# A change to a kernel

A Trainium2 kernel in Tile. Each change is traced through the code before it is run; then its result is given, and at the end why.

## The inputs

From the reference program:

~~~python
D_MODEL = 1024
BATCH = 1
SEQ = 512
DEPTH = 2
CTX_LEN = 256
GRID_W = 64
N_MIXERS = 3
E_BRANCH = 2 * D_MODEL
MLA_HEADS = D_MODEL // 64
MLA_NOPE = 128
MLA_ROPE = 64
MLA_V = 128
MLA_WIDTH = MLA_HEADS * MLA_V
MLA_Q_RANK = D_MODEL // 4
MLA_KV_RANK = D_MODEL // 8
MLA_SPLITS = (MLA_Q_RANK, MLA_Q_RANK + MLA_KV_RANK, MLA_Q_RANK + MLA_KV_RANK + MLA_ROPE)
MLA_IN = MLA_Q_RANK + MLA_KV_RANK + MLA_ROPE + MLA_WIDTH
ROPE_BASE = 10000.0
Q_BLOCK = 128
S5_GROUP = 16
S5_GROUPS = E_BRANCH // S5_GROUP
S5_STATE = 64
S5_CHUNK = 128
DT_MIN = 0.001
DT_MAX = 0.1
CONV_WIDTH = 31
CONV_PAD = CONV_WIDTH // 2
DEEPNORM_ALPHA = (2.0 * DEPTH) ** 0.25
DEEPNORM_BETA = (8.0 * DEPTH) ** -0.25
NORM_EPS = 1e-6
kernel_name = "hybrid_mla_s5_conformer_dit_block"
~~~

The reference program's inputs, by name, type and shape:

~~~text
x: float32 [1, 512, 1024]
c: float32 [1, 1024]
ctx: float32 [1, 256, 1024]
c_ctx: float32 [1024]
w_mod: float32 [2, 1024, 3072]
b_mod: float32 [2, 3072]
ln_g: float32 [2, 1024]
ln_b: float32 [2, 1024]
mla_w_in: float32 [1, 1024, 2496]
mla_q_norm: float32 [1, 256]
mla_kv_norm: float32 [1, 128]
mla_w_uq: float32 [1, 256, 3072]
mla_w_uk: float32 [1, 128, 16, 128]
mla_w_uv: float32 [1, 128, 16, 128]
mla_w_out: float32 [1, 2048, 1024]
s5_w_in: float32 [1, 1024, 4096]
s5_lam_re: float32 [1, 2, 128, 64]
s5_lam_im: float32 [1, 2, 128, 64]
s5_log_dt: float32 [1, 2, 128]
s5_b_re: float32 [1, 2, 128, 64, 16]
s5_b_im: float32 [1, 2, 128, 64, 16]
s5_c_re: float32 [1, 2, 128, 16, 64]
s5_c_im: float32 [1, 2, 128, 16, 64]
s5_d: float32 [1, 2048]
s5_w_glu: float32 [1, 2048, 4096]
s5_b_glu: float32 [1, 4096]
s5_w_out: float32 [1, 2048, 1024]
cv_w_in: float32 [0, 1024, 6144]
cv_dw: float32 [0, 31, 2048]
cv_dw_b: float32 [0, 2048]
cv_ln_g: float32 [0, 2048]
cv_ln_b: float32 [0, 2048]
cv_w_out: float32 [0, 2048, 1024]
~~~

## The kernel

This version passes the check below. Parts that the changes do not touch are left out, as marked.

~~~python
import itertools
from contextlib import ExitStack
import concourse.bass as bass
import concourse.tile as tile
from concourse import mybir
from concourse._compat import with_exitstack
from concourse.masks import make_identity
F32 = mybir.dt.float32
F32R = mybir.dt.float32r
I32 = mybir.dt.int32
AF = mybir.ActivationFunctionType
ALU = mybir.AluOpType
AX = mybir.AxisListType
PSUM = bass.MemoryType.PSUM
DRAM = bass.MemoryType.DRAM
P = 128
D = 1024
KC = D // P
TL, TC = 512, 256
T = TL + TC
NT = T // P
HEADS = 16
SCALE = 192.0 ** -0.5
ALPHA = 4.0 ** 0.25
EPS = 1e-6
@with_exitstack
def hybrid_mla_s5(ctx, tc, I, O):
    nc = tc.nc
    def mkpool(**k):
        return tc.tile_pool(**k) if k.get("space") == DRAM else tc.tile_pool(reuse_waits="tile", **k)
    pe, dve, act, pool, sp = nc.tensor, nc.vector, nc.scalar, nc.gpsimd, nc.sync
    def f(ap):
        return ap.bitcast(F32)
    const = ctx.enter_context(mkpool(name="const", bufs=1))
    dram = ctx.enter_context(mkpool(name="dram", bufs=1, space=DRAM))
    gvs = ctx.enter_context(ExitStack())
    gv = gvs.enter_context(mkpool(name="gv", bufs=HEADS, side="right"))
    ident = const.tile([P, P], F32, name="ident")
    make_identity(nc, ident)
    ones = const.tile([P, P], F32, name="ones")
    dve.memset(ones, 1.0)
    cT = const.tile([P, KC, 2], F32, name="cT")
    sp.dma_start(out=cT, in_=I["cT"])
    sT = const.tile([P, KC, 2], F32, name="sT")
    act.activation(sT, cT, AF.Tanh, scale=0.5)
    dve.scalar_tensor_tensor(sT, sT, 1.0, cT, op0=ALU.add, op1=ALU.mult)
    dve.tensor_scalar_mul(sT, sT, 0.5)
    bmod = const.tile([P, 2, 24], F32, name="bmod")
    pool.dma_start(out=bmod, in_=I["bmod"])
    nrm = const.tile([P, 3], F32, name="nrm")
    pool.dma_start(out=nrm, in_=I["nrm"])
    def split(hi, lo, src):
        return act.copy(hi, src).ins, dve.tensor_sub(lo, src, f(hi)).ins
    def wsplit(wp, src, n=1024):
        raw = wp.tile([P, n], F32, name="wraw", bufs=2)
        sp.dma_start(out=raw, in_=src)
        hi = wp.tile([P, n], F32R, name="whi")
        lo = wp.tile([P, n], F32R, name="wlo")
        split(hi, lo, raw)
        return hi, lo
    def half_split(src, hi, lo):
        act.activation(hi, src, AF.Copy, scale=0.5)
        dve.scalar_tensor_tensor(lo, src, 0.5, f(hi), op0=ALU.mult, op1=ALU.subtract)
        return hi, lo
    def mm3(ps, lh, ll, rh, rl, first, last):
        pe.matmul(ps, lh, rh, start=first, stop=False)
        pe.matmul(ps, lh, rl, start=False, stop=False)
        pe.matmul(ps, ll, rh, start=False, stop=last)
    LC = ((0, TL), (TL, T))
    FIRST = (0, 2, 3)
    modc, gtrow = {}, {}
    def mod_steps(blocks, wt, ps, work, n):
        mps = ps.tile([P, 512], F32, name="modps", bufs=2)
        rows = work.tile([P, 512], F32, name=f"modrow{n}", bufs=1)
        loaded = {}
        def load(kc):
            loaded[kc] = [wt()[:, :512] for _ in blocks]
            for w, (layer, c0) in zip(loaded[kc], blocks):
                sp.dma_start(out=w, in_=I["w_mod"][layer, kc * P:(kc + 1) * P, c0:c0 + 512])
        def step(kc):
            for j, w in enumerate(loaded.pop(kc)):
                pe.matmul(mps[32 * j:32 * j + 2, :], sT[:, kc, :], w, start=(kc == 0), stop=(kc == KC - 1))
            if kc == KC - 1:
                dve.memset(rows, 0.0)
                for j in range(4):
                    act.copy(rows[32 * j:32 * j + 2, :], mps[32 * j:32 * j + 2, :])
        return rows, [(lambda kc=kc: load(kc), lambda kc=kc: step(kc)) for kc in range(KC)]
    def ss_blocks(layer):
        return [(layer, 512 * j) for j in range(4)]
    GT_BLOCKS = [(layer, 2048 + 512 * j) for layer in range(2) for j in range(2)]
    def mod_ss(layer, rows, ps):
        cps = ps.tile([P, 512], F32, name="mm")[:, :32].rearrange("p (b j s) -> p b j s", j=4, s=2)
        sel = ident.rearrange("p (j x) -> p j x", x=32)[:, :, 0:2]
        for b in range(4):
            pe.matmul(cps[:, b, :, :], rows[:, P * b:P * (b + 1)], sel, start=True, stop=True)
        cps = cps.rearrange("p b j s -> p j b s")
        m = const.tile([P, 16, 2], F32, name=f"modc{layer}")
        dve.tensor_tensor(m.rearrange("p (j b) s -> p j b s", b=4), cps,
                          bmod[:, layer, 0:16].rearrange("p (j b) -> p j b", b=4).unsqueeze(3).broadcast_to([P, 4, 4, 2]),
                          op=ALU.add)
        dve.tensor_scalar_add(m[:, 8:16, :], m[:, 8:16, :], 1.0)
        modc[layer] = m
    def mod_gt(rows, work):
        for layer in range(2):
            gtrow[layer] = dram.tile([2, D], F32, name=f"gtd{layer}")
        for j, (layer, c0) in enumerate(GT_BLOCKS):
            q = slice(32 * j, 32 * j + 2)
            c = slice(c0 - 2048, c0 - 1536)
            br = work.tile([P, 512], F32, name="wmod", bufs=2)
            sp.dma_start(out=br[q, :], in_=I["bgt"][layer, c].unsqueeze(0).broadcast_to([2, 512]))
            dve.tensor_add(br[q, :], br[q, :], rows[q, :])
            sp.dma_start(out=gtrow[layer][:, c], in_=br[q, :])
    def newton_rsqrt(y, t, ms):
        act.activation(y, ms, AF.Abs_reciprocal_sqrt)
        dve.tensor_mul(t, y, y)
        dve.tensor_mul(t, t, ms)
        dve.tensor_scalar(t, t, -0.5, 1.5, op0=ALU.mult, op1=ALU.add)
        dve.tensor_mul(y, y, t)
    ws, order = {}, {}
    lo_, up_ = slice(0, 64), slice(64, 128)
    G = []
    GR, NCH = 128, 32
    lamd = dram.tile([P, 5, 3, GR], F32, name="lamd")
    pind = dram.tile([8, GR, 2, P], F32, name="pind")
    pwd = dram.tile([P, 2, 8, GR], F32, name="pwd")
    ccid = dram.tile([P, 3, GR], F32, name="ccid")
    wod = [dram.tile([P, 4, 2, P], F32, name=f"wod{i}") for i in range(NCH)]
    kd = dram.tile([GR, 16, 240], F32, name="kd")
    def s5_params(take, mm):
        def slots(k):
            return take()[:, :k * GR].rearrange("p (s g) -> p s g", g=GR)
        arena = [slots(6) for _ in range(3)]
        n = [0]
        def new():
            n[0] += 1
            return arena[n[0] // 6 % 3][:, n[0] % 6, :]
        def tt(a, b, op):
            o = new()
            dve.tensor_tensor(o, a, b, op=op)
            return o
        def ts(a, s1, op0, s2=None, op1=None):
            o = new()
            if s2 is None:
                dve.tensor_scalar(o, a, s1, None, op0=op0)
            else:
                dve.tensor_scalar(o, a, s1, s2, op0=op0, op1=op1)
            return o
        def stt(a, s, b, op0, op1):
            o = new()
            dve.scalar_tensor_tensor(o, a, s, b, op0=op0, op1=op1)
            return o
        A, S, M = ALU.add, ALU.subtract, ALU.mult
        T1, T2, keep, pk = slots(6), slots(6), slots(6), slots(6)
        def hold(i, a):
            dve.tensor_copy(T1[:, i, :], a)
            return T1[:, i, :]
        MAGIC = 12582912.0
        def rnd(a):
            return ts(a, MAGIC, A, MAGIC, S)
        def exp(x):
            x = ts(x, -104.0, ALU.max, 89.0, ALU.min)
            k = rnd(ts(x, 1.4426950408889634, M))
            r = stt(k, -0.693359375, x, M, A)
            r = stt(k, 2.12194440e-4, r, M, A)
            q = ts(r, 1.0 / 5040.0, M)
            for c in (1.0 / 720.0, 1.0 / 120.0, 1.0 / 24.0, 1.0 / 6.0, 0.5, 1.0):
                q = stt(q, c, r, A, M)
            k = ts(ts(k, 127.0, A, 0.0, ALU.max), 255.0, ALU.min, 8388608.0, M)
            ki = T2[:, 5, :].bitcast(I32)
            dve.tensor_copy(ki, k)
            return stt(q, 1.0, f(ki), A, M)
# ... lines 172 to 196 left out
        def cmul(dr, di, ar, ai, br, bi, t1, t2, eng=dve):
            eng.tensor_tensor(t1, ar, br, op=M)
            eng.tensor_tensor(t2, ai, bi, op=M)
            eng.tensor_tensor(dr, t1, t2, op=S)
            eng.tensor_tensor(t1, ar, bi, op=M)
            eng.tensor_tensor(t2, ai, br, op=M)
            eng.tensor_tensor(di, t1, t2, op=A)
        lre, lim, lbr, lbi, cr, ci = (keep[:, i, :] for i in range(6))
        dt, den = cr, T2[:, 4, :]
        sp.dma_start(out=lre, in_=I["lam"][:, 0, :])
        sp.dma_start(out=lim, in_=I["lam"][:, 1, :])
# ... lines 208 to 232 left out
        sp.dma_start(out=ccid, in_=T1[:, 1:4, :])
# ... lines 234 to 267 left out
    def s5_chunk(work, mm, c, pw, cci, half, dcol, eyek):
        gs = slice(4 * c, 4 * c + 4)
        cb = work.tile([P, 4, 2, 32], F32, name="cb", bufs=2)
        sp.dma_start(out=cb, in_=I["CB"][:, gs])
        wo = work.tile([P, 4, 2, P], F32, name="wo", bufs=2)
        t1 = work.tile([P, 4, 8, 16], F32, name="wt1", bufs=1)
        t2 = work.tile([P, 4, 8, 16], F32, name="wt2", bufs=1)
        cr, ci = (cb[:, :, r, 0:16].unsqueeze(2).broadcast_to([P, 4, 8, 16]) for r in range(2))
        pr, pi = (pw[:, r, :, gs].rearrange("p j g -> p g j").unsqueeze(3).broadcast_to([P, 4, 8, 16]) for r in range(2))
        wr, wi = (wo[:, :, r, :].rearrange("p g (j c) -> p g j c", c=16) for r in range(2))
        pool.tensor_tensor(t1, cr, pr, op=ALU.mult)
        pool.tensor_tensor(t2, ci, pi, op=ALU.mult)
        pool.tensor_tensor(wr, t1, t2, op=ALU.subtract)
        pool.tensor_tensor(t1, cr, pi, op=ALU.mult)
        pool.tensor_tensor(t2, ci, pr, op=ALU.mult)
        pool.tensor_tensor(wi, t1, t2, op=ALU.add)
        sp.dma_start(out=wod[c], in_=wo)
        b1 = work.tile([P, 4, 2, 16], F32, name="b1", bufs=1)
        b2 = work.tile([P, 4, 2, 16], F32, name="b2", bufs=1)
        bb = cb[:, :, :, 16:32]
        dve.tensor_tensor(b1, bb, cci[:, 0:2, gs].rearrange("p r g -> p g r").unsqueeze(3).broadcast_to([P, 4, 2, 16]),
                          op=ALU.mult)
        dve.tensor_tensor(b2, bb[:, :, ::-1, :], cci[:, 2, gs].unsqueeze(2).unsqueeze(3).broadcast_to([P, 4, 2, 16]),
                          op=ALU.mult)
        dve.tensor_tensor(b1, b1, b2, op=ALU.add)
        bk = work.tile([P, 4, 2, 48], F32, name="bk", bufs=1)
        dve.memset(bk[:, :, :, 32:48], 0.0)
        for d in range(2):
            act.activation(bk[:, :, :, 16 * d:16 * d + 16], b1, AF.Copy, scale=half[:, d:d + 1])
        o = mm(P)
        for r in range(2):
            for q in range(4):
                pe.matmul(o[32 * q:32 * q + 32, :], bk[:, q, r, 0:32], wo[:, q, r, :], start=(r == 0), stop=False)
        for r in range(2):
            for q in range(4):
                pe.matmul(o[32 * q:32 * q + 32, 0:16], bk[:, q, r, 16:48], wo[:, q, r, 112:128],
                          start=False, stop=(r == 1))
        ks = work.tile([P, P], F32, name="ks", bufs=2)
        act.copy(ks, o)
        dve.scalar_tensor_tensor(ks[:, 0:16], eyek, dcol[:, c:c + 1], ks[:, 0:16], op0=ALU.mult, op1=ALU.add)
        for q in range(4):
            sp.dma_start(out=kd[4 * c + q, :, 112:240], in_=ks[32 * q:32 * q + 16, :])
            sp.dma_start(out=kd[4 * c + q, :, 0:112], in_=ks[32 * q + 16:32 * q + 32, 0:112])
# ... lines 311 to 313 left out
    def win_load(c, pt, bt):
        gs = slice(4 * c, 4 * c + 4)
        sp.dma_start(out=pt, in_=pind[:, gs].rearrange("i g r x -> i (g r x)").unsqueeze(1).broadcast_to([8, 16, 1024]))
        sp.dma_start(out=bt, in_=I["Bc"][:, gs].rearrange("c g r x -> c (g r x)").unsqueeze(0).broadcast_to([8, 16, 1024]))
    def win_make(eng, pt, bt, t1, t2):
        pr, pi, br, bi = pt[:, :, 0], pt[:, :, 1], bt[:, :, 0], bt[:, :, 1]
        eng.tensor_tensor(t1, pr, br, op=ALU.mult)
        eng.tensor_tensor(t2, pi, bi, op=ALU.mult)
        eng.tensor_tensor(br, pi, br, op=ALU.mult)
        eng.tensor_tensor(bi, pr, bi, op=ALU.mult)
        eng.tensor_tensor(pr, t1, t2, op=ALU.add)
        eng.tensor_tensor(pi, br, bi, op=ALU.subtract)
    loaded = []
    def win_early(tables, scratch, engs, more):
        while stores:
            c, pt = stores.pop()
            wid[c] = dram.tile([P, 4, 2, P], F32, name=f"wid{c}")
# ... lines 331 to 339 left out
    with ExitStack() as ctx_:
        qkv = ctx_.enter_context(mkpool(name="qkv", bufs=1))
        cs = qkv.tile([P, 2, TL], F32, name="cs")
        K1 = qkv.tile([P, T], F32R, name="K1")
        K2 = qkv.tile([P, T], F32R, name="K2")
        Ch = qkv.tile([P, T], F32R, name="Ch")
        Cl = qkv.tile([P, T], F32R, name="Cl")
        Vh = qkv.tile([P, NT, P], F32R, name="Vh")
        Vl = qkv.tile([P, NT, P], F32R, name="Vl")
        Qh = [qkv.tile([P, T], F32R, name=f"Qh{i}") for i in range(2)]
        Ql = [qkv.tile([P, T], F32R, name=f"Ql{i}") for i in range(2)]
        ls = ctx_.enter_context(mkpool(name="l_s", bufs=1))
        def t768(dtype=F32):
            return ls.tile([P, T], dtype, name="t768", bufs=4)
        def t512():
            return ls.tile([P, 512], F32, name="wmod", bufs=2)
        lmm, lw = [None], [None]
        ropes, hd = {}, {}
        def qp(i):
            return ls.tile([P, 512], F32, name=f"modrow{i}")
        def turn_rows(dst, src):
            for i in range(8):
                sp.dma_start(out=dst[16 * i:16 * i + 16, :], in_=src[16 * (i ^ 1):16 * (i ^ 1) + 16, :])
        def stack(src, dst0, dst1, sl):
            act.copy(dst0[lo_, sl], src[lo_])
            act.copy(dst1[up_, sl], src[up_])
            dve.tensor_sub(dst0[up_, sl], src[lo_], f(dst0)[lo_, sl])
            dve.tensor_sub(dst1[lo_, sl], src[up_], f(dst1)[up_, sl])
        def rope_steps(hp):
            st = {}
            def load():
                raw = qp(0)[:, :256]
                sp.dma_start(out=raw, in_=I["uqr"][hp])
                st["w"] = lw[0]("whi"), lw[0]("wlo")
                split(*st["w"], raw)
                ropes[hp] = [(t768(F32R), ls.tile([P, TL], F32R, name=f"xp{e}", bufs=2))
                             for e in range(2)]
            def up(a, b):
                wh, wl = st["w"]
                o = lmm[0](b - a)
                for kc in range(2):
                    k = slice(kc * P, (kc + 1) * P)
                    mm3(o, wh[:, k], wl[:, k], Qh[kc][:, a:b], Ql[kc][:, a:b], kc == 0, kc == 1)
                return o
            def plain():
                load()
                (f0, _), (f1, _) = ropes[hp]
                st["q"], st["t"] = qp(1), qp(0)
                o = up(0, TL)
                act.copy(st["q"], o)
                turn_rows(st["t"], st["q"])
                stack(st["q"], f0, f1, slice(0, TL))
            def plain_ctx():
                (f0, _), (f1, _) = ropes[hp]
                stack(up(TL, T), f0, f1, slice(TL, T))
            def turned():
                (_, p0), (_, p1) = ropes[hp]
                q, t = st["q"], st["t"]
                dve.tensor_mul(q, q, cs[:, 0, :])
                dve.tensor_mul(t, t, cs[:, 1, :])
                dve.tensor_add(q, q, t)
                stack(q, p0, p1, slice(0, TL))
            return [plain, plain_ctx, turned]
        def abs_steps(h):
            st = hd.setdefault(h, {})
            def fold():
                wa = t512()
                sp.dma_start(out=wa, in_=I["absw"][h])
                st["u"] = ls.tile([P, P], F32R, name="uh", bufs=1), ls.tile([P, P], F32R, name="ul", bufs=1)
                split(*st["u"], wa[:, 384:512])
                st["a"] = ls.tile([P, 2, P], F32R, name="ah", bufs=1), ls.tile([P, 2, P], F32R, name="al", bufs=1)
                o = lmm[0](256).rearrange("p (a b) -> p a b", b=P)
                for i in range(2):
                    pe.matmul(o[:, i, :], wa[:, i * P:(i + 1) * P], wa[:, 256:384], start=True, stop=True)
                split(*st["a"], o)
                st["q"] = [ls.tile([P, T], F32R, name=n) for n in (("qd0", "qd1"), ("ckv", "kr"))[h % 2]]
            def absorb(a, b):
                ah, al = st["a"]
                qh, ql = st["q"]
                o = lmm[0](b - a)
                for kc in range(2):
                    mm3(o, ah[:, kc, :], al[:, kc, :], Qh[kc][:, a:b], Ql[kc][:, a:b], kc == 0, kc == 1)
                split(qh[:, a:b], ql[:, a:b], o)
            return [fold, lambda: absorb(0, TL), lambda: absorb(TL, T)]
        def prep(h):
            s = abs_steps(h)
            if h % 2 == 0:
                r = rope_steps(h // 2)
                return [[s[0], r[0]], [s[1]], [r[1], s[2]], [r[2]], []]
            return [[s[0]], [s[1]], [s[2]], [], []]
        with mkpool(name="in_h", bufs=KC) as hp, mkpool(name="in_w", bufs=3) as wp, \
                mkpool(name="in_p", bufs=6, space=PSUM) as ps:
            work = ls
            def mm(n=512):
                return ps.tile([P, 512], F32, name="mm")[:, :n]
            lmm[0], lw[0] = mm, lambda n: wp.tile([P, 1024], F32R, name=n)[:, :256]
            hh, hl, first = [], [], {}
            modc[0] = const.tile([P, 16, 2], F32, name="modc0")
            sel = work.tile([P, 2, 2], F32, name="sel")
            row1 = work.tile([P, 512], F32, name="modrow1", bufs=1)
            sTw = row1[:, 0:256].rearrange("p (k x) -> p k x", x=32)
            dve.memset(sTw, 0.0)
            dve.tensor_copy(sTw[:, :, 0:2], sT)
            i4 = ident.rearrange("p (j x) -> p j x", x=32)
            dve.tensor_add(sel, i4[:, 0:2, 0:2], i4[:, 2:4, 0:2])
            wtile = itertools.cycle(["G"] * 16 + ["qd0", "qd1", "ckv", "kr"] + ["G"] * 4)
            def mod_part(q):
                mps = ps.tile([P, 512], F32, name="modps", bufs=2)
                rows = work.tile([P, 512], F32, name="modrow0", bufs=1)[:, :256]
                for k0, k1 in ((0, 3), (3, 6), (6, 8)):
                    ws_ = []
                    for j in range(2):
                        n = next(wtile)
                        w = (gv if n == "G" else work).tile([P, T], F32, name=n)[:, :256 * (k1 - k0)].rearrange("p (k c) -> p k c", c=256)
                        c0 = 1024 * j + 256 * q
                        src = I["w_mod"][0, k0 * P:k1 * P, c0:c0 + 256]
                        sp.dma_start(out=w, in_=src.rearrange("(k p) c -> p k c", p=P))
                        ws_.append(w)
                    for kc in range(k0, k1):
                        for j in range(2):
                            g = 32 * (j + 2 * (kc % 2))
                            pe.matmul(mps[g:g + 32, :256], sTw[:, kc, :], ws_[j][:, kc - k0, :],
                                      start=(kc < 2), stop=(kc >= KC - 2))
                dve.tensor_copy(rows, mps[:, :256])
                cps = mps[:, 256:264].rearrange("p (b j s) -> p b j s", j=2, s=2)
                for b in range(2):
                    pe.matmul(cps[:, b], rows[:, P * b:P * (b + 1)], sel, start=True, stop=True)
                m = modc[0].rearrange("p (j b) s -> p j b s", b=8)[:, :, 2 * q:2 * q + 2]
                bias = bmod[:, 0, 0:16].rearrange("p (j b) -> p j b", b=8)[:, :, 2 * q:2 * q + 2]
# ... lines 469 to 472 left out
            def h_load(kc):
                xt = t768()
                last_x[0] = sp.dma_start(out=xt, in_=I["xT"][:, kc, :]).ins
                return xt
            def h_make(kc, xt):
                for s, (a, b) in enumerate(LC):
                    act.activation(xt[:, a:b], xt[:, a:b], AF.Identity, scale=modc[0][:, 8 + kc, s:s + 1],
                                   bias=modc[0][:, kc, s:s + 1])
                h1 = hp.tile([P, T], F32R, name="hh")
                h2 = hp.tile([P, T], F32R, name="hl")
                dve.tensor_copy(h1, xt)
                dve.tensor_sub(h2, xt, f(h1))
                hh.append(h1)
                hl.append(h2)
            def proj_mm(os, w, kcs, parts):
                wh, wl = w
                for o, (a, b) in zip(os, parts):
                    for kc in kcs:
                        k = slice(kc * P, (kc + 1) * P)
                        mm3(o, wh[:, k], wl[:, k], hh[kc][:, a:b], hl[kc][:, a:b], kc == 0, kc == KC - 1)
            def proj(m, parts=LC):
                if m in first:
                    return first.pop(m)
                w = wsplit(wp, I["win0"][m])
                out = [mm(b - a) for a, b in parts]
                proj_mm(out, w, range(KC), parts)
                return out
# ... lines 500 to 529 left out
            def both(dst, pss):
                for o, (a, b) in zip(pss, LC):
                    act.copy(dst[:, a:b], o)
            ckv = work.tile([P, T], F32, name="ckv", bufs=1)
            kr = work.tile([P, T], F32, name="kr", bufs=1)
# ... lines 535 to 538 left out
            for i in range(2):
                q = work.tile([P, T], F32, name=f"qd{i}", bufs=1)
# ... lines 541 to 546 left out
            def gate_w():
                if len(G) + len(wg) < HEADS:
                    wg.append(wsplit(wp, I["win0"][4 + len(G) + len(wg)]))
            def gate(m):
                w = wg.pop(0)
                G.append(gv.tile([P, T], F32, name="G"))
                gate_w()
                for a, b in LC:
                    o = mm(b - a)
                    proj_mm([o], w, range(KC), [(a, b)])
                    yield 1
                    act.activation(G[m][:, a:b], o, AF.Tanh, scale=0.5)
                    dve.scalar_tensor_tensor(G[m][:, a:b], G[m][:, a:b], 1.0, o, op0=ALU.add, op1=ALU.mult)
            gate_w()
            gate0 = gate(0)
            rms([ckv], [2], 128)
            dve.tensor_mul(kr[:, 0:TL], kr[:, 0:TL], cs[:, 0, :])
            dve.tensor_mul(tmp, tmp, cs[:, 1, :])
            dve.tensor_add(kr[:, 0:TL], kr[:, 0:TL], tmp)
            next(gate0)
            rms(qd, [0, 1], 256)
            act.copy(K1[lo_], kr[lo_])
            act.copy(K2[up_], kr[up_])
            dve.tensor_sub(K2[lo_], kr[lo_], f(K1)[lo_])
            dve.tensor_sub(K1[up_], kr[up_], f(K2)[up_])
            dve.tensor_copy(Ch, ckv)
            dve.tensor_sub(Cl, ckv, f(Ch))
            for j in range(2):
                tp = mm(384)
                for i in range(3):
                    pe.transpose(tp[:, i * P:(i + 1) * P], ckv[:, (3 * j + i) * P:(3 * j + i + 1) * P], ident)
                tp = tp.rearrange("p (a b) -> p a b", b=P)
                split(Vh[:, 3 * j:3 * j + 3, :], Vl[:, 3 * j:3 * j + 3, :], tp)
# ... lines 580 to 582 left out
            turn_ = itertools.cycle(("qd0", "qd1", "ckv", "kr", "wmod", "wmod", "t768", "t768"))
            def wt():
                n = next(turn_)
                if n == "wmod":
                    return t512()
                return t768() if n == "t768" else work.tile([P, T], F32, name=n, bufs=1)
            rows1, steps1 = mod_steps(GT_BLOCKS, wt, ps, work, 1)
            rows2, steps2 = mod_steps(ss_blocks(1), wt, ps, work, 0)
            steps = iter(steps1 + steps2)
            ends = {8: lambda: mod_gt(rows1, work), 16: lambda: mod_ss(1, rows2, ps)}
            ready, done = [], itertools.count(1)
            def mod_more():
                n = next(done)
                ends.get(n - 2, lambda: None)()
                if ready:
                    ready.pop()()
                for load, step in itertools.islice(steps, 1):
                    load()
                    ready.append(step)
            par = s5_params(lambda: gv.tile([P, T], F32, name="G"), mm)
            next(par)
            prep0 = dict(zip(range(11, HEADS), prep(0)))
            for m in range(HEADS):
                for _ in gate0 if m == 0 else gate(m):
                    mod_more()
                for fn in prep0.pop(m, ()):
                    fn()
                if m >= 1:
                    next(par, None)
                    next(par, None)
        with mkpool(name="at_s", bufs=2) as work, mkpool(name="at_p", bufs=2, space=PSUM) as ps, \
                mkpool(name="at_sc", bufs=2, space=PSUM) as ps_sc, \
                mkpool(name="at_tr", bufs=2, space=PSUM) as ps_tr:
            def mm(n=512):
                return ps.tile([P, 512], F32, name="mm")[:, :n]
            lmm[0], lw[0] = mm, lambda n: work.tile([P, 256], F32R, name=n, bufs=1)
            units = [(h, u) for h in range(HEADS) for u in range(5)]
            un = [{} for _ in units]
            def score(i):
                h, u = units[i]
                qh, ql = hd[h]["q"]
                xf, xp = ropes[h // 2][h % 2]
                half, kx, kh = (lo_, K2, K1) if h % 2 == 0 else (up_, K1, K2)
                sc = ps_sc.tile([P, 1024], F32, name="sc")
                un[i]["sc"] = sc
                for o, tt, a, b, xr in (((sc[:, 0:TL], u, 0, TL, xp), (sc[:, TL:T], u, TL, T, xf)) if u < 4 else
                                        ((sc[:, 0:TC], 4, TL, T, xf), (sc[:, 512:512 + TC], 5, TL, T, xf))):
                    ts = slice(tt * P, (tt + 1) * P)
                    pe.matmul(o, qh[:, ts], Ch[:, a:b], start=True, stop=False)
                    pe.matmul(o, qh[:, ts], Cl[:, a:b], start=False, stop=False)
                    pe.matmul(o, ql[:, ts], Ch[:, a:b], start=False, stop=False)
                    pe.matmul(o, xr[half, ts], kh[half, a:b], start=False, stop=False)
                    pe.matmul(o, xr[:, ts], kx[:, a:b], start=False, stop=True)
            def softmax(i):
                h, u = units[i]
                sc = un[i]["sc"]
                parts = [(sc[:, 0:T], 0, T)] if u < 4 else [(sc[:, 0:TC], 0, TC), (sc[:, 512:512 + TC], TC, 2 * TC)]
                p = work.tile([P, T], F32, name="p", bufs=2)
                un[i]["p"] = p
                for s, a, b in parts:
                    mx = work.tile([P, 4], F32, name="mx", bufs=6)
                    dve.reduce_max(mx[:, 0:1], s, axis=AX.X)
                    dve.tensor_scalar_mul(mx[:, 1:2], mx[:, 0:1], -SCALE)
                    act.activation(p[:, a:b], s, AF.Exp, bias=mx[:, 1:2], scale=SCALE, accum_out=mx[:, 2:3])
                    dve.reciprocal(mx[:, 3:4], mx[:, 2:3])
                    act.activation(p[:, a:b], p[:, a:b], AF.Copy, scale=mx[:, 3:4])
            def turn(i):
                h, u = units[i]
                p = un[i]["p"]
                if u in (0, 2, 4):
                    un[i]["pt"] = work.tile([P, NT, 256], F32R, name="pth"), work.tile([P, NT, 256], F32R, name="ptl")
                else:
                    un[i]["pt"] = un[i - 1]["pt"]
                pth, ptl = un[i]["pt"]
                if u < 4:
                    es = slice((u % 2) * P, (u % 2 + 1) * P)
                    todo = [([0, 1, 2], slice(0, 3), es), ([3, 4, 5], slice(3, 6), es)]
                else:
                    todo = [([0, 1], slice(0, 2), slice(0, P)), ([2, 3], slice(0, 2), slice(P, 2 * P))]
                for cols, js, es in todo:
                    tp = ps_tr.tile([P, 512], F32, name="tr")[:, :384].rearrange("p (a b) -> p a b", b=P)
                    for n, j in enumerate(cols):
                        pe.transpose(tp[:, n, :], p[:, j * P:(j + 1) * P], ident)
                    split(pth[:, js, es], ptl[:, js, es], tp[:, :len(cols), :])
            def values(i):
                h, u = units[i]
                pth, ptl = un[i]["pt"]
                nk, k0 = (NT, 0) if u < 4 else (2, 4)
                o = mm(256)
                for j in range(nk):
                    mm3(o, Vh[:, k0 + j, :], Vl[:, k0 + j, :], pth[:, j, :], ptl[:, j, :], j == 0, j == nk - 1)
                un[i]["o"] = work.tile([P, 256], F32R, name="oh"), work.tile([P, 256], F32R, name="ol")
                split(*un[i]["o"], o)
            def up_values(i):
                h, u = units[i]
                o = mm(256)
                mm3(o, *hd[h]["u"], *un[i]["o"], True, True)
                v = G[h][:, (u // 2) * 256:(u // 2 + 1) * 256]
                dve.tensor_mul(v, o, v)
                un[i].clear()
            half = work.tile([P, 2], F32, name="half", bufs=1)
            sp.dma_start(out=half, in_=I["half"])
            dcol = work.tile([P, NCH], F32, name="dcol", bufs=1)
            eyek = work.tile([P, 16], F32, name="eyek", bufs=1)
            sp.dma_start(out=dcol, in_=I["dcol"])
            sp.dma_start(out=eyek, in_=I["eyek"])
            pw = work.tile([P, 2, 8, GR], F32, name="pw", bufs=1)
            cci = work.tile([P, 3, GR], F32, name="cci", bufs=1)
            sp.dma_start(out=pw, in_=pwd)
            sp.dma_start(out=cci, in_=ccid)
            LAST = 3 * NCH // 2
            score(0)
            softmax(0)
            for i, (h, u) in enumerate(units + [(HEADS, 0), (HEADS, 0)]):
                if i + 1 < len(units) and u == 0:
                    nxt = prep(h + 1) if h + 1 < HEADS else [[]] * 5
                if i < len(units):
                    turn(i)
                if i + 1 < len(units):
                    score(i + 1)
                if i + 1 < len(units):
                    softmax(i + 1)
                if 0 <= i - 1 < len(units) and units[i - 1][1] in (1, 3, 4):
                    values(i - 1)
                if 0 <= i - 2 < len(units) and units[i - 2][1] in (1, 3, 4):
                    up_values(i - 2)
                if i + 1 < len(units):
                    for fn in nxt[u]:
                        fn()
                n_s5 = 2 * (i + 1) // 3
                if 2 * i // 3 < n_s5 <= NCH:
                    s5_chunk(work, mm, n_s5 - 1, pw, cci, half, dcol, eyek)
                if i == len(units) - 8:
                    raw = t512()
                    sp.dma_start(out=raw, in_=I["wout0"][0, :, 0:512])
                    ws[0, 0] = [ls.tile([P, 512], F32R, name=f"xp{e}", bufs=2) for e in range(2)]
                    split(*ws[0, 0], raw)
                    v_first = half_split(G[0], t768(F32R), t768(F32R))
                if i == LAST:
                    btp = work.tile([P, 2, 4, 2, P], F32, name="pw", bufs=1)
                if LAST < i < len(units) - 1 and i % 3 != 0:
                    win_early(lambda: (work.tile([P, 4, 2, P], F32, name="wo", bufs=2), btp[:, len(early) % 2]),
                              lambda: [work.tile([P, 4, P], F32, name=f"wt{k}", bufs=1) for k in (1, 2)], [pool],
                              i < len(units) - 7)
    x1d = dram.tile([TL, D], F32, name="x1d")
    lnc = const.tile([P, 2, KC], F32, name="lnc")
    sp.dma_start(out=lnc, in_=I["lnc"])
    aff = const.tile([P, 2, KC, 2], F32, name="aff")
    m1 = modc[1]
    lb = [lnc[:, i, :].unsqueeze(2).broadcast_to([P, KC, 2]) for i in range(2)]
    dve.tensor_tensor(aff[:, 0], m1[:, 8:16, :], lb[0], op=ALU.mult)
    dve.tensor_tensor(aff[:, 1], m1[:, 8:16, :], lb[1], op=ALU.mult)
    dve.tensor_tensor(aff[:, 1], aff[:, 1], m1[:, 0:8, :], op=ALU.add)
    def pools(*ps):
        es = ExitStack()
        return es, [es.enter_context(mkpool(**p)) for p in ps]
    def norm_cols(work, st):
        mv = work.tile([P, 5], F32, name="bnmv", bufs=2)
        dve.bn_aggr(mv[:, 0:2], st)
        dve.tensor_scalar_add(mv[:, 2:3], mv[:, 1:2], EPS)
        newton_rsqrt(mv[:, 3:4], mv[:, 4:5], mv[:, 2:3])
        return mv[:, 0:1], mv[:, 3:4]
    ps = ctx.enter_context(mkpool(name="ps", bufs=4, space=PSUM))
    ps2 = [ctx.enter_context(mkpool(name=f"ps2{i}", bufs=1, space=PSUM)) for i in range(2)]
    def bank():
        return ps.tile([P, 512], F32, name="mm")
    def two(i):
        return ps2[i % 2].tile([P, 2, 512], F32, name="mm2")
    def six():
        t = two(0)
        return [bank() for _ in range(4)] + [t[:, 0], t[:, 1]]
# ... lines 754 to 757 left out
    def wload(n, h):
        raw = owp.tile([P, 512], F32, name="wraw", bufs=2)
        sp.dma_start(out=raw, in_=I["wout0"][h, :, 512 * n:512 * (n + 1)])
        wh = owp.tile([P, 512], F32R, name="whi")
        wl = owp.tile([P, 512], F32R, name="wlo")
        order[n, h] = split(wh, wl, raw)
        ws[n, h] = (wh, wl)
    def out_mm(o, tt, h, n):
        ts = slice(tt * P, (tt + 1) * P)
        v = v_first if (h, n) == (0, 0) else vs[h]
        mm3(o, v[0][:, ts], v[1][:, ts], *ws[n, h], h == 0, h == HEADS - 1)
    o = six()
    wl = [(n, h) for n in range(2) for h in range(HEADS)][1:]
    def wahead(n):
        for _ in range(n):
            if wl:
                wload(*wl.pop(0))
    def values_to(n):
        for h in range(len(vs), min(n, HEADS)):
            vp = v1p if h < 8 else v2p
            with ExitStack() as es:
                for ins in order.get((0, h - 0), ()):
                    es.enter_context(tc.issue_after(ins))
                vs.append(half_split(G[h], vp.tile([P, T], F32R, name="vh"), vp.tile([P, T], F32R, name="vl")))
    wahead(2)
    values_to(2)
    def win_c(more=True):
        win_early(lambda: [wcp.tile([P, 4, 2, P], F32, name=n, bufs=3) for n in ("pt", "bt")],
                  lambda: [wcp.tile([P, 4, P], F32, name=f"t{i}") for i in range(2)], [pool, dve], more)
# ... lines 787 to 796 left out
    acc = [ap_.tile([P, 512], F32, name="acc") for _ in range(NT)]
    for tt in range(NT):
        act.copy(acc[tt], o[tt])
    def res_load(tt, n):
        c = slice(512 * n, 512 * n + 512)
        if (n, tt // 4) not in gates0:
            g = gates0[n, tt // 4] = xp.tile([P, 512], F32, name="g", bufs=2)
            sp.dma_start(out=g, in_=gtrow[0][tt // 4:tt // 4 + 1, c].broadcast_to([P, 512]))
        x = xp.tile([P, 512], F32, name="x")
        sp.dma_start(out=x, in_=I["xp"][tt * P:(tt + 1) * P, c])
        return x, gates0[n, tt // 4]
# ... lines 808 to 810 left out
    for h in range(HEADS):
# ... lines 812 to 815 left out
        if h < 9:
            if h % 2:
                win_c()
            if 2 <= h < 8:
# ... lines 820 to 823 left out
                bst.append(xp.tile([P, 2, 6], F32, name="bnst", bufs=NT))
# ... lines 825 to 833 left out
    H1 = [p.tile([P, 2, KC, n], F32R, name="h1") for p, n in ((h1p, TL), (h1cp, TC))]
    GLU_ORDER = [(m, k, h) for h in range(2) for m in range(4) for k in (1, 0)]
# ... lines 836 to 840 left out
    def wnext():
        while wsrc and len(wq) < 3:
            raw = wp.tile([P, D], F32, name="wraw", bufs=2)
            wdma[0].dma_start(out=raw, in_=wsrc.pop(0))
            wh = wp.tile([P, D], F32R, name="whi")
            wl = wp.tile([P, D], F32R, name="wlo")
            split(wh, wl, raw)
            wq.append((wh, wl))
        return wq.pop(0)
    def proj1(w, s):
        wh, wl = w
        o = bank()[:, :(TL, TC)[s]]
        for kc in range(KC):
            k = slice(kc * P, (kc + 1) * P)
            mm3(o, wh[:, k], wl[:, k], H1[s][:, 0, kc, :], H1[s][:, 1, kc, :], kc == 0, kc == KC - 1)
        return o
    with mkpool(name="o_s", bufs=1, side="right") as work:
        def norm(tt):
# ... lines 859 to 862 left out
            z = work.tile([P, 512], F32, name="z", bufs=3)
# ... lines 864 to 875 left out
        def modulated(tt, z):
            s = tt // 4
            v = work.tile([P, KC, P], F32, name="v", bufs=2)
# ... lines 879 to 903 left out
    def win_chunk(c):
        pt = wins[c] = winp.tile([P, 4, 2, P], F32, name="pt", bufs=4)
        if c in wid:
            sp.dma_start(out=pt, in_=wid[c])
            return
        bt = winp.tile([P, 4, 2, P], F32, name="bt", bufs=1)
        win_load(c, pt, bt)
        win_make(pool, pt, bt, *(winp.tile([P, 4, P], F32, name=f"t{i}", bufs=1) for i in range(2)))
    ud = [dram.tile([8, P, 96], F32, name=f"ud{m}") for m in range(16)]
    gd = [dram.tile([P, TL], F32, name=f"gd{m}") for m in range(16)]
    stes, (stp,) = pools(dict(name="st", bufs=4))
    ST = [stp.tile([P, 2, 32, 64], F32, name="st") for _ in range(4)]
    lamt = stp.tile([P, 5, 3, GR], F32, name="lamt", bufs=1)
    sp.dma_start(out=lamt, in_=lamd)
    ues, (up,) = pools(dict(name="u_s", bufs=2))
    us, scs = {}, {}
    def u_tile(m):
        w = w_first.pop(0) if w_first else wnext()
        ol = o_first.pop(0) if o_first else proj1(w, 0)
        oc = proj1(w, 1)
        ub = up.tile([P, 8, 96], F32, name="ub", bufs=1)
        act.copy(ub[:, :, 0:64], ol.rearrange("p (i k) -> p i k", k=64))
        act.copy(ub[:, :, 64:96], oc.rearrange("p (i k) -> p i k", k=32))
        act.dma_start(out=ud[m].rearrange("i p k -> p i k"), in_=ub)
    def u_load(m):
        us[m] = up.tile([P, 8, 96], F32, name="u", bufs=3)
        sp.dma_start(out=us[m], in_=ud[m].rearrange("i (c g) k -> (i c) (g k)", g=8))
    def s_tile(m):
        if m % 2 == 0:
            scs[m // 2] = up.tile([P, 2, 16, 32], F32, name="sc")
# ... lines 934 to 949 left out
    def lam(l, gs, tail):
        n = gs.stop - gs.start
        a = lamt[:, l, 0, gs].unsqueeze(1)
        b = lamt[:, l, 1:3, gs]
        if tail:
            return a.unsqueeze(3).broadcast_to([P, 2, n, tail]), b.unsqueeze(3).broadcast_to([P, 2, n, tail])
        return a.broadcast_to([P, 2, n]), b
    def tree(k):
        x = scs.pop(k)
        gs = slice(16 * k, 16 * k + 16)
        for l in range(5):
            n = 16 >> l
            a = up.tile([P, 2, 16, n], F32, name=f"tr{l}", bufs=1)
            b = up.tile([P, 2, 16, 16], F32, name="trb", bufs=1)[:, :, :, :n]
# ... lines 964 to 972 left out
    def recur(q, work, eng):
        st = ST[q]
        lr, li = lam(0, slice(32 * q, 32 * q + 32), 0)
        for k in range(63):
            t1 = work.tile([P, 2, 32], F32, name="rt1", bufs=4)
            t2 = work.tile([P, 2, 32], F32, name="rt2", bufs=4)
            eng.tensor_tensor(t1, st[:, :, :, k], lr, op=ALU.mult)
            eng.tensor_tensor(t2, st[:, ::-1, :, k], li, op=ALU.mult)
            eng.tensor_tensor(st[:, :, :, k + 1], st[:, :, :, k + 1], t1, op=ALU.add)
            eng.tensor_tensor(st[:, :, :, k + 1], st[:, :, :, k + 1], t2, op=ALU.add)
            yield
    rec = []
    def pull(n):
        for _ in range(n):
            for r in list(rec):
                if next(r, 0) == 0:
                    rec.remove(r)
# ... lines 990 to 1009 left out
    def gates(n, tile):
        for m in itertools.islice(todo, n):
            o = proj1(wnext(), 0)
            g = tile()[:, :TL]
            act.activation(g, o, AF.Tanh, scale=0.5)
            dve.scalar_tensor_tensor(g, g, 1.0, o, op0=ALU.add, op1=ALU.mult)
            sp.dma_start(out=gd[m], in_=g)
            pull(4)
    todo = iter(range(16))
    def gg():
        return stp.tile([P, TL], F32, name="gg", bufs=1)
# ... lines 1021 to 1026 left out
    def y_load(m):
        if m % 2 == 0:
            toe[m] = toe[m + 1] = ep.tile([P, 16, P], F32, name="toe")
            src = kd.rearrange("g c x -> c g x")
            for i in range(8):
                sp.dma_start(out=toe[m][16 * i:16 * i + 16], in_=src[:, 8 * m:8 * m + 16, 16 * (7 - i):16 * (7 - i) + P])
        wo = [ep.tile([P, 4, 2, P], F32, name="wo", bufs=5) for _ in range(2)]
        for c in range(2):
            sp.dma_start(out=wo[c], in_=wod[2 * m + c])
        u = ep.tile([P, 8, 96], F32, name="u", bufs=3)
        sp.dma_start(out=u, in_=ud[m].rearrange("i (c g) k -> (i c) (g k)", g=8))
        ins[m] = wo, u
    sm, ot = {}, {}
    def states(m):
        sm[m] = ep.tile([P, 2, 8, 64], F32, name="sm")
        src = ST[m // 4][:, :, 8 * (m % 4):8 * (m % 4) + 8, :]
        act.copy(sm[m][lo_], src[lo_])
        act.copy(sm[m][up_], src[up_, :, :, ::-1])
    def y_tile(m):
# ... lines 1046 to 1056 left out
        if m % 2 == 0:
            ot[m // 2] = ep.tile([P, 8, 2, 64], F32, name="ot")
        dve.tensor_copy(ot[m // 2][:, :, m % 2, :].rearrange("p j (g c) -> p g j c", c=16),
                        o.rearrange("p g (j c) -> p g j c", c=16))
    V, VV = {}, []
    def gelu(n):
# ... lines 1063 to 1066 left out
        for e in range(2):
            y = o[:, :, e, :]
            t = ep.tile([P, 8, 64], F32, name="t", bufs=1)
# ... lines 1070 to 1097 left out
    for m in range(16):
# ... lines 1099 to 1108 left out
        if m % 4 == 2:
            VV.append(stp.tile([P, 4, 2, TL], F32R, name="st"))
# ... lines 1111 to 1115 left out
    ges, (work,) = pools(dict(name="g_s", bufs=2, side="right"))
    ZZ = [h1p.tile([P, 8, 2, TL], F32R, name="h1"), zp.tile([P, 8, 2, TL], F32R, name="z")]
    bg = const.tile([P, 32], F32, name="bg")
    sp.dma_start(out=bg, in_=I["bglu"])
    dve.tensor_scalar_mul(bg[:, 16:32], bg[:, 16:32], 0.5)
    while GLU_ORDER:
        m, k, h = glu_mm()
        if (k, h) == (0, 1):
            g = work.tile([P, TL], F32, name="g")
            sp.dma_start(out=g, in_=gd[m])
            t = work.tile([P, TL], F32, name="t2")
# ... lines 1127 to 1134 left out
    with mkpool(name="f_s", bufs=1, side="right") as work:
        rows = {}
        for n, src in (("gt", gtrow[1][0:1, :]), ("g0", I["lnr"][0, 0:1, :]), ("b0", I["lnr"][1, 0:1, :]),
                       ("g1", I["lnr"][0, 1:2, :]), ("b1", I["lnr"][1, 1:2, :])):
            if n == "b1":
                rows[n] = stp.tile([P, 5, 3, GR], F32, name="lamt", bufs=1).rearrange("p a b c -> p (a b c)")[:, :D]
            else:
                rows[n] = work.tile([P, D], F32, name=f"row_{n}")
            sp.dma_start(out=rows[n], in_=src.broadcast_to([P, D]))
        def residual(tt):
            x = work.tile([P, D], F32, name="x1", bufs=2)
            sp.dma_start(out=x, in_=x1d[tt * P:(tt + 1) * P, :])
            pool.tensor_tensor(x, x, rows["g0"], op=ALU.mult)
            pool.tensor_tensor(x, x, rows["b0"], op=ALU.add)
            return x
# ... lines 1150 to 1152 left out
        def out_mm1(tt, m, w, ns=(0, 1)):
            ts = slice(tt * P, (tt + 1) * P)
            for n in ns:
                c = slice(512 * n, 512 * n + 512)
                mm3(o[tt][n], Z[m][0][:, ts], Z[m][1][:, ts], w[0][:, c], w[1][:, c], m == 0, m == 15)
        wlast = [stp.tile([P, 2, 2, D], F32R, name="st") for _ in range(4)]
        for m in range(8):
# ... lines 1160 to 1162 left out
            raw = wp.tile([P, D], F32, name="wraw", bufs=2)
# ... lines 1164 to 1166 left out
        for tt in range(4):
# ... lines 1168 to 1171 left out
            z = work.tile([P, D], F32, name="z", bufs=2)
# ... lines 1173 to 1176 left out
            st = work.tile([P, 2, 6], F32, name="bnst", bufs=2)
# ... lines 1178 to 1181 left out
            dve.scalar_tensor_tensor(z, z, r, rows["b1"], op0=ALU.mult, op1=ALU.add)
# ... lines 1183 to 1191 left out
    rows = TL // 64
# ... lines 1193 to 1201 left out
def lay_out(inp):
    import numpy as np
    g = {k: np.asarray(v) for k, v in inp.items()}
    def ptok(a):
        n, d = a.shape
        return a.reshape(n // 8, 8, d).transpose(1, 0, 2).reshape(n, d)
    def cont(a):
        return np.ascontiguousarray(a)
    xp = np.concatenate([ptok(g["x"][0]), ptok(g["ctx"][0])], 0)
    A = {"xp": xp, "xT": cont(xp.T.reshape(KC, P, T).transpose(1, 0, 2))}
# ... lines 1212 to 1215 left out
    def mtiles(w):
        K, M = w.shape
        return w.reshape(K // P, P, M // P, P).transpose(2, 1, 0, 3).reshape(M // P, P, K)
    w = g["mla_w_in"][0]
    kr = w[:, 384:448]
# ... lines 1221 to 1229 left out
    def dp(a):
        return np.moveaxis(a, 2, 1).reshape(P, 128, *a.shape[3:])
# ... lines 1232 to 1258 left out
def kernel(**inputs):
# ... lines 1260 to 1264 left out
    for name, a in lay_out({k: v for k, v in inputs.items() if not k.startswith("cv_")}).items():
        a = _np.ascontiguousarray(a)
        arrays[f"in_{name}_dram"] = a
        ins[name] = nc.dram_tensor(f"in_{name}_dram", a.shape, mybir.dt.from_np(a.dtype), kind="ExternalInput").ap()
    out = nc.dram_tensor("out_0_dram", (TL, D), F32, kind="ExternalOutput").ap()
# ... lines 1270 to 1274 left out
~~~

## The check

Each version is built for the chip and then run in the instruction-level simulator with its race detector on. The run must end, and the outputs must be finite and agree with the reference within bounds. A version can fail by a data race, a semaphore race, a deadlock, NaN or inf, wrong values, a read of memory that it has not written, or a refusal by the build. The simulator fills memory that was never written with NaN and refuses most reads of bytes that still belong to an earlier tile. Tile gives a tile its slot at its first write; tiles of one tag take their slots in the order in which the code first writes them, while other ready work may be reordered; a deadlock over slots is found when the kernel is built.

## Change 1, to the kernel above

~~~diff
--- before.py
+++ after.py
@@ -69,22 +69,25 @@
     LC = ((0, TL), (TL, T))
     FIRST = (0, 2, 3)
     modc, gtrow = {}, {}
-    def mod_steps(blocks, wt, ps, work, n):
-        mps = ps.tile([P, 512], F32, name="modps", bufs=2)
-        rows = work.tile([P, 512], F32, name=f"modrow{n}", bufs=1)
+    def mod_steps(blocks, work, ls, mm, sTw):
+        rows = work.tile([P, 512], F32, name="mrow", bufs=1)
         loaded = {}
-        def load(kc):
-            loaded[kc] = [wt()[:, :512] for _ in blocks]
-            for w, (layer, c0) in zip(loaded[kc], blocks):
-                sp.dma_start(out=w, in_=I["w_mod"][layer, kc * P:(kc + 1) * P, c0:c0 + 512])
-        def step(kc):
-            for j, w in enumerate(loaded.pop(kc)):
-                pe.matmul(mps[32 * j:32 * j + 2, :], sT[:, kc, :], w, start=(kc == 0), stop=(kc == KC - 1))
-            if kc == KC - 1:
-                dve.memset(rows, 0.0)
-                for j in range(4):
-                    act.copy(rows[32 * j:32 * j + 2, :], mps[32 * j:32 * j + 2, :])
-        return rows, [(lambda kc=kc: load(kc), lambda kc=kc: step(kc)) for kc in range(KC)]
+        def load(k0):
+            for kc in range(k0, k0 + 2):
+                loaded[kc] = [ls.tile([P, 512], F32, name="wmod", bufs=2) if (2, kc, j) == (2, k0 + 1, 3) else
+                              work.tile([P, 512], F32, name="mw", bufs=min(4 * 2, 7)) for j in range(4)]
+                for w, (layer, c0) in zip(loaded[kc], blocks):
+                    sp.dma_start(out=w, in_=I["w_mod"][layer, kc * P:(kc + 1) * P, c0:c0 + 512])
+        def step(k0):
+            mps = mm()
+            for kc in range(k0, k0 + 2):
+                for j, w in enumerate(loaded.pop(kc)):
+                    pe.matmul(mps[32 * j:32 * j + 32, :], sTw[:, kc, :], w, start=(kc == k0), stop=(kc == k0 + 2 - 1))
+            if k0 == 0:
+                act.copy(rows, mps)
+            else:
+                dve.tensor_add(rows, rows, mps)
+        return rows, [(lambda kc=kc: load(kc), lambda kc=kc: step(kc)) for kc in range(0, KC, 2)]
     def ss_blocks(layer):
         return [(layer, 512 * j) for j in range(4)]
     GT_BLOCKS = [(layer, 2048 + 512 * j) for layer in range(2) for j in range(2)]
@@ -580,31 +583,12 @@
             for i in range(2):
                 dve.tensor_copy(Qh[i], qd[i])
                 dve.tensor_sub(Ql[i], qd[i], f(Qh[i]))
-            turn_ = itertools.cycle(("qd0", "qd1", "ckv", "kr", "wmod", "wmod", "t768", "t768"))
-            def wt():
-                n = next(turn_)
-                if n == "wmod":
-                    return t512()
-                return t768() if n == "t768" else work.tile([P, T], F32, name=n, bufs=1)
-            rows1, steps1 = mod_steps(GT_BLOCKS, wt, ps, work, 1)
-            rows2, steps2 = mod_steps(ss_blocks(1), wt, ps, work, 0)
-            steps = iter(steps1 + steps2)
-            ends = {8: lambda: mod_gt(rows1, work), 16: lambda: mod_ss(1, rows2, ps)}
-            ready, done = [], itertools.count(1)
-            def mod_more():
-                n = next(done)
-                ends.get(n - 2, lambda: None)()
-                if ready:
-                    ready.pop()()
-                for load, step in itertools.islice(steps, 1):
-                    load()
-                    ready.append(step)
             par = s5_params(lambda: gv.tile([P, T], F32, name="G"), mm)
             next(par)
             prep0 = dict(zip(range(11, HEADS), prep(0)))
             for m in range(HEADS):
                 for _ in gate0 if m == 0 else gate(m):
-                    mod_more()
+                    pass
                 for fn in prep0.pop(m, ()):
                     fn()
                 if m >= 1:
@@ -691,17 +675,27 @@
             sp.dma_start(out=pw, in_=pwd)
             sp.dma_start(out=cci, in_=ccid)
             LAST = 3 * NCH // 2
+            sTw = work.tile([P, KC, 32], F32, name="sTw", bufs=1)
+            dve.memset(sTw, 0.0)
+            dve.tensor_copy(sTw[:, :, 0:2], sT)
+            def mod_rest():
+                for blocks, end in ((GT_BLOCKS, lambda r: mod_gt(r, ls)), (ss_blocks(1), lambda r: mod_ss(1, r, ps))):
+                    rows, steps = mod_steps(blocks, work, ls, mm, sTw)
+                    for load, step in steps:
+                        load()
+                        yield 1
+                        step()
+                    end(rows)
+            rest = mod_rest()
             score(0)
             softmax(0)
             for i, (h, u) in enumerate(units + [(HEADS, 0), (HEADS, 0)]):
-                if i + 1 < len(units) and u == 0:
-                    nxt = prep(h + 1) if h + 1 < HEADS else [[]] * 5
+                if i + 1 < len(units):
+                    if u == 0:
+                        nxt = prep(h + 1) if h + 1 < HEADS else [[]] * 5
+                    score(i + 1)
                 if i < len(units):
                     turn(i)
-                if i + 1 < len(units):
-                    score(i + 1)
-                if i + 1 < len(units):
-                    softmax(i + 1)
                 if 0 <= i - 1 < len(units) and units[i - 1][1] in (1, 3, 4):
                     values(i - 1)
                 if 0 <= i - 2 < len(units) and units[i - 2][1] in (1, 3, 4):
@@ -709,9 +703,12 @@
                 if i + 1 < len(units):
                     for fn in nxt[u]:
                         fn()
+                    softmax(i + 1)
                 n_s5 = 2 * (i + 1) // 3
                 if 2 * i // 3 < n_s5 <= NCH:
                     s5_chunk(work, mm, n_s5 - 1, pw, cci, half, dcol, eyek)
+                if i >= 3 and (i - 3) % 8 == 0:
+                    next(rest, None)
                 if i == len(units) - 8:
                     raw = t512()
                     sp.dma_start(out=raw, in_=I["wout0"][0, :, 0:512])
~~~

### Trace

1. The hunks in order.
   - `mod_steps` takes `(blocks, work, ls, mm, sTw)`. Its weights go to tag `mw` (7 slots) plus one tile per load in tag `wmod` of `ls` (2 slots). Its rows go to tag `mrow`, and its PSUM comes from tag `mm` for two k-tiles at a time.
   - In the input phase `wt`, `mod_more`, both `mod_steps` calls and their end calls go; the gate loop body becomes `pass`.
   - In the attention phase a tile `sTw` [P, 8, 32] and a generator `mod_rest` are added.
   - In the loop `score(i + 1)` moves before `turn(i)`, and `softmax(i + 1)` moves after the `nxt[u]` functions.
   - `next(rest, None)` runs at i = 3, 11, 19, 27, 35, 43, 51, 59, 67, 75.

2. The new matmuls. `sTw[:, kc, :]` is [128, 32] and `w` is [128, 512], so each output is `mps[32 * j:32 * j + 32, :]`, one quadrant of one 2 KiB bank. `start=(kc == k0)` fires once per j. Does one start clear another group's bits? The Trainium skill's PSUM page gives the zero region as bank × written quadrants, and the four j lie in four quadrants, so no. `act.copy(rows, mps)` then finds all 128 partitions written: rows 2 to 31 of each quadrant are 0 · w = 0 from `dve.memset(sTw, 0.0)`. `dve.tensor_add(rows, rows, mps)` has one PSUM input, which is legal.

3. Names. `mm`, `ps` and `work` in `mod_rest` are bound in the enclosing function and are the attention pools when the generator runs. The earlier `sTw` was used by `mod_part`, which runs in the input phase before the rebinding. `mod_gt(r, ls)` gets the `wmod` tag it had. The last resumption with work is i = 67: `mod_ss` sets `modc[1]` there, and `m1 = modc[1]` is read after the loop. These close.

4. Space, in bytes per partition.
   - const about 1932; gv 16 × 3072 = 49152; qkv 4096 + 12288 + 6144 + 12288 = 34816.
   - ls: t768 12288, wmod 4096, modrow 4096, xp 8192, uh/ul 1024, ah/al 2048, four named tiles 12288, sel 16; total 44048.
   - at_s before: whi/wlo 2048, p 6144, mx 96, pth/ptl 24576, oh/ol 4096, small 200, pw 8192, cci 1536, cb 2048, wo 8192, wt1/wt2 4096, b1/b2 1024, bk 1536, ks 1024; total 64808.
   - New: mrow 2048, mw 14336, sTw 1024 = 17408, so at_s is 82216.
   - The sum is 212164 against about 212,800. Padding small tiles to 32 bytes adds about 156, leaving about 500. Tiles in left-out lines (`rms` among them) could change this, but the printed lines fit.

5. The reorder. Does `score(i + 1)` find its operands? For i = 4 it reads `hd[1]["q"]`, which was set and filled by `nxt[0..2]` at i = 0 to 2. Tag `sc` has 2 slots: `score(i + 1)` needs the slot of sc(i - 1), whose softmax was written in iteration i - 2. Then `softmax(i + 1)` precedes `turn(i + 1)` in the next iteration. This closes.

6. `mw` slots. `load(k0)` makes eight tiles. The test `(2, kc, j) == (2, k0 + 1, 3)` is true for the eighth, so seven are `mw` and one is `wmod`. At i = 11 the generator runs `step(0)` before `load(2)`, so the seven `mw` readers are written before the reuse. This closes for `mw`. The `wmod` tile, called W0, stays live from i = 3 to `step(0)` at i = 11.

7. Who else holds `wmod`? `fold` does `wa = t512()`, then `split(*st["u"], wa[:, 384:512])` into `uh`/`ul` with `bufs=1`. `prep(h + 1)` runs its fold at i = 5h. The previous `uh`, of head h, is read by `mm3(o, *hd[h]["u"], *un[i]["o"], True, True)` in `up_values`, for the units u = 1, 3, 4 of head h, at i = 5h + 3, 5h + 5 and 5h + 6. So the split for head h + 1 cannot write `uh` until the `up_values` of i = 5h + 6, and `wa` of head h + 1 keeps its slot until then.

8. Does that already fill the passing code? wa(h + 1) lives from 5h to 5h + 6 and wa(h + 2) starts at 5h + 5. Two slots are enough, with both occupied during the overlap. The old `mod_more` uses of `wmod` were in the input phase, where each load is consumed at the next call. So the passing code closes, with no slot to spare at the overlap.

9. The changed code for the first heads.
   - wa(0) is freed in the input phase, since `uh` was empty.
   - i = 0: fold(1) takes slot A. Its split waits for uh(0), read last by `up_values(4)`, written at i = 6.
   - i = 3: `load(0)` puts W0 in slot B. W0 is read only by `step(0)`, at i = 11.
   - i = 5: `values(4)`, `up_values(3)`, then fold(2) asks for wa(2). A holds wa(1), B holds W0. No third slot exists, whichever way slots are picked.

10. Can the scheduler reach past this by running `up_values(4)` early? Its output is `o = mm(256)`, tag `mm` of `at_p`. fold(2) at i = 5 also takes `lmm[0](256)`, the same tag, and comes earlier. Tiles of one tag are first written in code order, so `up_values(4)` cannot write its `mm` tile before fold(2) writes its own. fold(2)'s first write is `pe.matmul(o[:, i, :], wa[:, i * P:(i + 1) * P], ...)`, which needs wa(2) loaded.

11. The cycle: wa(2) waits for slot A; A waits for the split of fold(1); that waits for uh(0)'s release by `up_values(4)`; that waits in the `mm` order for fold(2); fold(2) waits for wa(2). The other exit, slot B, waits for `step(0)`, whose `mps = mm()` at i = 11 is also behind fold(2) in the `mm` order. Both exits are closed.

12. Remaining places: `mod_gt` at i = 35 takes four more `wmod` tiles, and later loads repeat the same holding. `next(rest, None)` at i = 75 is harmless. No unordered access appears in the printed lines, since Tile tracks the tile accesses.

13. Weighing: space is tight but sums to a fit, and the arithmetic of the modulation is sound. The slot cycle of steps 9 to 11 rests on printed lines and arises on every schedule, because either free slot needs work behind fold(2). The forecast is a deadlock over slots, found while the kernel is built.

Verdict before the run: it deadlocks (chance of passing: 6 in 100).

### Result

The version deadlocked.

~~~text
DeadlockException: Deadlock detected!
Tile uh_2111 (needed by I-2113, InstTensorCopy from kernel.py::53) is waiting for a slot of tag 'uh' (without tag= or offset=, a tile's tag is its name) of pool 'l_s' (bufs=1); all of that tag's slots are held by uh_1719.
Tile wmod_2533 (needed by I-2534, InstDMACopy from kernel.py::410) is waiting for a slot of tag 'wmod' (without tag= or offset=, a tile's tag is its name) of pool 'l_s' (bufs=2); all of that tag's slots are held by wmod_2109, wmod_2385.
Tile mw_3169 (needed by I-3173, InstDMACopy from kernel.py::80) is waiting for a slot of tag 'mw' (without tag= or offset=, a tile's tag is its name) of pool 'at_s' (bufs=7); all of that tag's slots are held by mw_2374, mw_2375, mw_2376, mw_2377, mw_2382, mw_2383, mw_2384.
Tile pw_6644 (needed by I-6700, InstDMACopy from kernel.py::320) is waiting for a slot of tag 'pw' (without tag= or offset=, a tile's tag is its name) of pool 'at_s' (bufs=1); all of that tag's slots are held by pw_2059.
Tile bk_2772 (needed by I-2773, InstMemset from kernel.py::297) is waiting for a slot of tag 'bk' (without tag= or offset=, a tile's tag is its name) of pool 'at_s' (bufs=1); all of that tag's slots are held by bk_2604.
Tile b1_2864 (needed by I-2866, InstTensorTensor from kernel.py::291) is waiting for a slot of tag 'b1' (without tag= or offset=, a tile's tag is its name) of pool 'at_s' (bufs=1); all of that tag's slots are held by b1_2767.
Tile cb_3110 (needed by I-3111, InstDMACopy from kernel.py::274) is waiting for a slot of tag 'cb' (without tag= or offset=, a tile's tag is its name) of pool 'at_s' (bufs=2); all of that tag's slots are held by cb_2852, cb_3017.
Tile pth_2912 (needed by I-2917, InstTensorCopy from kernel.py::53) is waiting for a slot of tag 'pth' (without tag= or offset=, a tile's tag is its name) of pool 'at_s' (bufs=2); all of that tag's slots are held by pth_2503, pth_2691.
[cut]
~~~

## Trying a fix

Steps 9 to 11 found it: uh_2111 waits on uh_1719, and wmod_2533 on wmod_2109 (fold) and wmod_2385 (the eighth weight, named W0). The repair takes the eighth weight out of `wmod`; an eighth turn of `mw` needs only the first `step` matmul and no bytes.

~~~diff
--- before.py
+++ after.py
@@ -75,6 +75,5 @@
         def load(k0):
             for kc in range(k0, k0 + 2):
-                loaded[kc] = [ls.tile([P, 512], F32, name="wmod", bufs=2) if (2, kc, j) == (2, k0 + 1, 3) else
-                              work.tile([P, 512], F32, name="mw", bufs=min(4 * 2, 7)) for j in range(4)]
+                loaded[kc] = [work.tile([P, 512], F32, name="mw", bufs=7) for j in range(4)]
                 for w, (layer, c0) in zip(loaded[kc], blocks):
                     sp.dma_start(out=w, in_=I["w_mod"][layer, kc * P:(kc + 1) * P, c0:c0 + 512])
~~~

The eighth load now waits until `step` has read the first `mw` tile; the eighth weight takes no `wmod` tile, so both `wmod` slots return to the folds. Meanwhile `mps` holds one of two `mm` slots. At i = 35 the `mod_gt` tiles wait for `up_values(34)`, which no longer waits for them. Space stays at about 212164 bytes per partition. A second fault hidden in left-out lines remains the main risk. Chance of passing: 83 in 100.

The patched version passed the check.

The run confirms that moving the eighth weight to `mw` cures the slot cycle; it ran in the simulator, not on a chip. Given up is an overlap: the eighth load starts only after its own step's first matmul. One wording is false: `up_values(34)`, "which no longer waits for them", never waited for the `mod_gt` tiles, since `mod_gt` takes no `mm` tile.

## Why change 1 failed

The deciding rule is the check's slot rule: tiles of one tag are first written in code order, so at least one holder must be able to free its slot without work that is ordered behind the waiting tile. The link through `mm` follows from the code; the message, as far as it is printed, names no `mm` tile. Before the change, each weight load was consumed at the next `mod_more` call, in the input phase, so the folds of the attention loop had both `wmod` slots.

On a chip. The build stops while the instructions are being ordered, so no program exists and nothing reaches a chip.

The trace in hindsight. The forecast was right, and steps 9 to 11 decided it. The patched version bears out that the eighth weight was the fault: the folds, `uh` with `bufs=1` and the new loop order stayed, and the build passed. The patched version keeps the same tags and slot counts and passes, so the space does fit. The trace named no second fault, and none showed.

To carry over. When a change takes a tile from a tag that other code already uses, list the holders from first write to last use, read or write, and check, wherever a further tile must wait for a slot, that at least one holder can be freed without work that is ordered behind the waiting tile, through the same tag's order or another's.
